# A change to a kernel

A Trainium2 kernel in Tile. Each change is traced through the code before it is run; then its result is given, and at the end why.

## The inputs

From the reference program:

~~~python
D_MODEL = 1024
BATCH = 1
SEQ = 256
DEPTH = 2
ATT_HEADS = 8
ATT_HEAD_DIM = 64
ATT_WIDTH = ATT_HEADS * ATT_HEAD_DIM
POOL_GROUPS = 4
POOL_GROUP_DIM = 64
POOL_WIDTH = POOL_GROUPS * POOL_GROUP_DIM
POOL_WINDOWS = (2, 4, 8, 16)
HGRN_HEADS = 4
HGRN_KEY_DIM = 64
HGRN_VAL_DIM = 64
HGRN_WIDTH = HGRN_HEADS * HGRN_KEY_DIM
MIX_WIDTH = ATT_WIDTH + POOL_WIDTH + HGRN_HEADS * HGRN_VAL_DIM
DILATED_GROUPS = ((128, 1), (512, 4), (2048, 16))
NUM_BUCKETS = 32
MAX_DISTANCE = 1024
HGRN_CHUNK = 64
D_FF = 2816
IN_SPLITS = (ATT_WIDTH, ATT_WIDTH, ATT_WIDTH, POOL_WIDTH,
             HGRN_WIDTH, HGRN_HEADS * HGRN_VAL_DIM, HGRN_WIDTH, HGRN_WIDTH,
             HGRN_HEADS * HGRN_VAL_DIM)
IN_COLS = sum(IN_SPLITS)
EPS = 1e-6
NEG = -1e30
kernel_name = "hybrid_dilated_pool_hgrn2_encoder"
_drawn_inputs = setup_inputs
def setup_inputs(seed: int = 0) -> dict:
    key = jax.random.key(seed)
    ks = jax.random.split(key, 20)
    nrm = lambda k, shape, sc: jax.random.normal(k, shape, jnp.float32) * sc
    return {
        "x": nrm(ks[0], (BATCH, SEQ, D_MODEL), 1.0),
        "ffn1_norm": 1.0 + nrm(ks[1], (DEPTH, D_MODEL), 0.1),
        "ffn1_w_gate": nrm(ks[2], (DEPTH, D_MODEL, D_FF), D_MODEL ** -0.5),
        "ffn1_w_up": nrm(ks[3], (DEPTH, D_MODEL, D_FF), D_MODEL ** -0.5),
        "ffn1_w_down": nrm(ks[4], (DEPTH, D_FF, D_MODEL), D_FF ** -0.5),
        "mix_norm": 1.0 + nrm(ks[5], (DEPTH, D_MODEL), 0.1),
        "w_in": nrm(ks[6], (DEPTH, D_MODEL, IN_COLS), D_MODEL ** -0.5),
        "q_norm": 1.0 + nrm(ks[7], (DEPTH, ATT_HEADS, ATT_HEAD_DIM), 0.1),
        "k_norm": 1.0 + nrm(ks[8], (DEPTH, ATT_HEADS, ATT_HEAD_DIM), 0.1),
        "rel_bias": nrm(ks[9], (NUM_BUCKETS, ATT_HEADS), 0.5),
        "pool_w": nrm(ks[10], (DEPTH, POOL_GROUPS, POOL_GROUP_DIM, POOL_GROUP_DIM), POOL_GROUP_DIM ** -0.5),
        "pool_scale": 1.0 + nrm(ks[11], (DEPTH, POOL_WIDTH), 0.1),
        "hgrn_lb_logits": nrm(ks[12], (2, DEPTH, HGRN_WIDTH), 1.0),
        "hgrn_norm": 1.0 + nrm(ks[13], (DEPTH, HGRN_VAL_DIM), 0.1),
        "w_out": nrm(ks[14], (DEPTH, MIX_WIDTH, D_MODEL), MIX_WIDTH ** -0.5),
        "ffn2_norm": 1.0 + nrm(ks[15], (DEPTH, D_MODEL), 0.1),
        "ffn2_w_gate": nrm(ks[16], (DEPTH, D_MODEL, D_FF), D_MODEL ** -0.5),
        "ffn2_w_up": nrm(ks[17], (DEPTH, D_MODEL, D_FF), D_MODEL ** -0.5),
        "ffn2_w_down": nrm(ks[18], (DEPTH, D_FF, D_MODEL), D_FF ** -0.5),
    }
def setup_inputs(seed=0):
    import zlib
    import numpy as np
    out = dict(_drawn_inputs(seed))
    spreads = {}
    factors = {'q_norm': 4.349, 'k_norm': 4.621}
    for name, (base, spread) in spreads.items():
        noise = np.random.default_rng([zlib.crc32(name.encode()), seed]).standard_normal(out[name].shape)
        drawn = base * np.exp(spread * noise) if base else spread * noise
        out[name] = __import__('jax').numpy.asarray(drawn.astype(out[name].dtype))
    for name, factor in factors.items():
        out[name] = (out[name] * factor).astype(out[name].dtype)
    return out
~~~

## The kernel

This version passes the check below. Parts that the changes do not touch are left out, as marked.

~~~python
from contextlib import ExitStack
import numpy as np
import concourse.bass as bass
import concourse.tile as tile
from concourse import mybir
F32 = mybir.dt.float32
F32R = mybir.dt.float32r
U8 = mybir.dt.uint8
AF = mybir.ActivationFunctionType
ALU = mybir.AluOpType
PSUM = bass.MemoryType.PSUM
DRAM = bass.MemoryType.DRAM
P = 128
D = 1024
T = 256
KC = D // P
DFF = 2816
NB = DFF // 256
DEPTH = 2
EPS = 1e-6
NEG = -1e30
LEVELS = (1, 2, 4, 8, 16)
C_GAIN = 0
C_QG = 48
C_KG = 56
C_PS = 64
C_HN = 68
C_LB = 70
C_PW = 78
N_PRM = C_PW + 512
K_ID = 0
K_BO = 128
N_CST = 256
HALF = 1024
IN_NAMES = ("hq", "q", "k", "zh", "hg", "v")
OUT_NAMES = ("pool", "rec", "a0", "a1")
WIDE = ("q", "k", "zh", "v")
IN_STEPS = [(nm, c) for nm in IN_NAMES for c in range(4 if nm in WIDE else 2)]
ORDER = (
    (
        "c:0 ga c:1 gb c:2 uv c:3 c:4 mm:0 c:5 put:0 mm:1 up:2 ns:q c:6 put:1 mm:2 up:4 c:7 put:2 nq:0 c:8 mm:4 up:8 nq:1 put:4 "
        "c:9 mm:8 up:16 ns:k put:8 c:10 mm:16 up:32 put:16 c:11 nk:0 mm:32 up:64 put:32 c:12 sc:0 nk:1 mm:64 up:128 "
        "c:13 put:64 sc:1 mm:128 join c:14 sc:2 tr:0 tr:1 put:128 band c:15 sc:3 tr:2 tr:3 rec pool c:16 tr:4 tr:5 "
        "rnorm c:17 tr:6 tr:7 c:18 c:19 o:pool pv:0 pv:1 pv:2 o:rec pv:3 o:a0 o:a1 "
    ),
    (
        "c:0 ga c:1 gb c:2 uv c:3 c:4 c:5 mm:0 ns:q put:0 mm:1 up:2 c:6 put:1 mm:2 up:4 c:7 put:2 nq:0 c:8 mm:4 up:8 nq:1 put:4 "
        "c:9 mm:8 up:16 ns:k put:8 c:10 mm:16 up:32 put:16 c:11 nk:0 mm:32 up:64 put:32 c:12 sc:0 nk:1 mm:64 up:128 "
        "c:13 put:64 sc:1 mm:128 join c:14 sc:2 tr:0 tr:1 put:128 band c:15 sc:3 tr:2 tr:3 rec pool c:16 tr:4 tr:5 "
        "rnorm c:17 tr:6 tr:7 c:18 c:19 o:pool pv:0 pv:1 pv:2 o:rec pv:3 o:a0 o:a1 "
    ),
)
LOOK = 4
POOL_HALVES = ((3, 4, 5, 7, 8, 9, 12, 16, 20, 22, 24, 25, 27, 28, 29, 31), (2, 5, 6, 7, 8, 12, 16, 18, 19, 20, 21, 23, 24, 25, 26, 27, 28, 29, 31))
T2 = 10
FFN_HALVES = 6 * NB
IN_HALVES = 24
OUT_HALVES = 8
N_HALVES = DEPTH * (2 * FFN_HALVES + IN_HALVES + OUT_HALVES)
class Trunk:
    def __init__(self, ctx, tc, x_in, xt_in, wall, prm_in, rel_in, cst_in, cst2_in, msk_in, band_in, y_out):
        self.tc, self.nc = tc, tc.nc
        self.wall, self.y_out = wall, y_out
        nc = self.nc
        pool = lambda name, bufs=1, **k: ctx.enter_context(tc.tile_pool(name=name, bufs=bufs, **k))
        self.cp = pool("const")
        self.stg = pool("stage", 4)
        self.whl = pool("whl", LOOK + 1)
        self.xp = pool("xp")
        self.wk = pool("wk", 2)
        self.mx = pool("mx")
        self.pg = pool("pg", 4, space=PSUM)
        self.py = pool("py", 4, space=PSUM)
        self.dr = pool("dr", space=DRAM)
        self.stage_t, self.split_t = {}, {}
        self.n_dma = 0
        self.n_split = 0
        self.cur = 0
        self.pending = None
        self.x = self.cp.tile([P, 2, D], F32, name="x")
        self.prm = self.cp.tile([P, N_PRM], F32, name="prm")
        self.cst = self.cp.tile([P, N_CST], F32, name="cst")
        self.msk = self.cp.tile([P, 2 * len(LEVELS), 64], U8, name="msk")
        self.ones = self.cp.tile([P, P], F32, name="ones")
        self.bias = self.cp.tile([P, 2, 8, T], F32, name="bias")
        self.lbc = self.cp.tile([P, 3, 4], F32, name="lbc")
        self.band = self.cp.tile([P, 4, 2, T], F32, name="band")
        self.qgs = self.cp.tile([P, 8], F32, name="qgs")
        self.xt0 = self.bias[:, 0]
        self.cp.tile([P, 16], F32, name="pad0")
        xr = xt_in.rearrange("p (k t) -> p k t", k=KC)
        nc.scalar.dma_start(self.prm[:, 0:C_PW], prm_in[:, 0:C_PW])
        w0 = self.stage_t[0] = self.stg.tile([P, HALF], F32, tag="stage", name="stage")
        self.n_dma = 1
        for j in range(4):
            if j < 2:
                q = slice(j * HALF // 2, (j + 1) * HALF // 2)
                nc.sync.dma_start(w0[:, q], wall[0][:, q])
            nc.sync.dma_start(self.xt0[:, 2 * j:2 * j + 2, :], xr[:, 2 * j:2 * j + 2, :])
        self.feed_dma(2)
        self.prm_in, self.cst_in = prm_in, cst_in
        self.ident = self.cst[:, K_ID:K_ID + P]
        nc.scalar.dma_start(self.ident, cst_in[:, K_ID:K_ID + P])
        nc.scalar.dma_start(self.x, x_in.rearrange("p (t d) -> p t d", t=2))
        self.bones = self.cp.tile([P, P], F32R, name="bones")
        cols = self.cp.tile([P, 4], F32, name="cols")
        self.eps, self.one = (cols[:, n:n + 1] for n in range(2))
        nc.vector.memset(self.eps, EPS)
        nc.vector.memset(self.one, 1.0)
        nc.vector.memset(self.ones, 1.0)
        self.rel_in, self.cst2_in, self.msk_in, self.band_in = rel_in, cst2_in, msk_in, band_in
    def feed_dma(self, upto):
        nc = self.nc
        while self.n_dma <= min(upto, N_HALVES - 1):
            t = self.stg.tile([P, HALF], F32, tag="stage", name="stage")
            nc.sync.dma_start(t, self.wall[self.n_dma])
            self.stage_t[self.n_dma] = t
            self.n_dma += 1
    def feed_split(self, upto):
        while self.n_split <= min(upto, N_HALVES - 1):
            self.split_part(self.n_split, 0, HALF)
            self.n_split += 1
    def split_part(self, i, c0, c1):
        nc = self.nc
        self.feed_dma(i)
        if c0 == 0:
            self.split_t[i] = (self.whl.tile([P, HALF], F32R, tag="hi", name="whi"),
                               self.whl.tile([P, HALF], F32R, tag="lo", name="wlo"))
        (hi, lo), st, s = self.split_t[i], self.stage_t[i], slice(c0, c1)
        nc.scalar.activation(hi[:, s], st[:, s], AF.Copy)
        eng = nc.gpsimd if self.on_pool(i) else nc.vector
        eng.tensor_tensor(lo[:, s], st[:, s], hi[:, s].bitcast(F32), op=ALU.subtract)
    def on_pool(self, i):
        l, n = divmod(i, N_HALVES // DEPTH)
        return n - FFN_HALVES in POOL_HALVES[l]
    def ahead(self, i):
        self.feed_dma(i + LOOK + 4)
        self.feed_split(i + LOOK)
    def mm3(self, out, wh, wl, ah, al, start, stop):
        nc = self.nc
        nc.tensor.matmul(out, lhsT=wh, rhs=ah, start=start, stop=False, skip_group_check=True)
        nc.tensor.matmul(out, lhsT=wh, rhs=al, start=False, stop=False, skip_group_check=True)
        nc.tensor.matmul(out, lhsT=wl, rhs=ah, start=False, stop=stop, skip_group_check=True)
    def mm3t(self, out, ah, al, wh, wl, start, stop):
        nc = self.nc
        nc.tensor.matmul(out, lhsT=ah, rhs=wh, start=start, stop=False, skip_group_check=True)
        nc.tensor.matmul(out, lhsT=ah, rhs=wl, start=False, stop=False, skip_group_check=True)
        nc.tensor.matmul(out, lhsT=al, rhs=wh, start=False, stop=stop, skip_group_check=True)
    def half(self, i, n):
        hi, lo = self.split_t[i]
        v = lambda t: t.rearrange("p (k c) -> p k c", k=n)
        return v(hi), v(lo)
    def late_turn(self):
        if self.pending is not None:
            self.pending()
            self.pending = None
    def gate_up(self, i0, gu, mid=None):
        for q in range(4):
            if q == 1:
                self.late_turn()
            if q == 2 and mid is not None:
                mid()
            self.ahead(i0 + q)
            wh, wl = self.half(i0 + q, 2)
            for tt in range(2):
                s = slice(tt * P, tt * P + P)
                for kk in range(2):
                    k = 2 * q + kk
                    self.mm3t(gu[tt], self.xh[:, k, s], self.xl[:, k, s], wh[:, kk, :], wl[:, kk, :],
                              start=(k == 0), stop=(k == KC - 1))
    def proj_pair(self, i0, accs, mid=None):
        self.ahead(i0)
        ws = [self.half(i0 + n, KC) for n in range(4)]
        order = [(kc, n) for kc in range(4) for n in range(4)] + [(kc, n) for n in range(4) for kc in range(4, KC)]
        for kc, n in order:
            if (kc, n) == (2, 0):
                self.late_turn()
            if (kc, n) == (KC - 1, 1) and mid is not None:
                mid()
            wh, wl = ws[n]
            self.mm3(accs[n // 2][:, n % 2, :], wh[:, kc, :], wl[:, kc, :], self.xh[:, kc, :], self.xl[:, kc, :],
                     start=(kc == 0 and n % 2 == 0), stop=(kc == KC - 1 and n % 2 == 1))
    def proj_half(self, i, acc, c):
        self.ahead(i)
        wh, wl = self.half(i, KC)
        for kc in range(KC):
            self.mm3(acc[:, c, :], wh[:, kc, :], wl[:, kc, :], self.xh[:, kc, :], self.xl[:, kc, :],
                     start=(kc == 0 and c == 0), stop=(kc == KC - 1 and c == 1))
    def wide_half(self, i, accs, c):
        self.ahead(i)
        wh, wl = self.half(i, 2)
        for tt in range(2):
            s = slice(tt * P, tt * P + P)
            for kk in range(2):
                k = 2 * c + kk
                self.mm3t(accs[tt], self.xh[:, k, s], self.xl[:, k, s], wh[:, kk, :], wl[:, kk, :],
                          start=(k == 0), stop=(k == KC - 1))
    def down(self, i, ys, ah, al, first, last, mid=None, post=None):
        for dh in range(2):
            self.ahead(i + dh)
# ... lines 201 to 210 left out
    def t2(self, name, dt=F32):
        return self.wk.tile([P, 2, T], dt, tag="t2", name=name, bufs=T2)
    def split(self, src):
        hi, lo = self.t2("hi", F32R), self.t2("lo", F32R)
        self.nc.scalar.activation(hi, src, AF.Copy)
        self.nc.vector.tensor_tensor(lo, src, hi.bitcast(F32), op=ALU.subtract)
        return hi, lo
    def new_xt(self):
        self.xh = self.xp.tile([P, KC, T], F32R, tag="xh", name="xh")
        self.xl = self.xp.tile([P, KC, T], F32R, tag="xl", name="xl")
        self.ss = self.wk.tile([P, 64], F32, tag="ss", name="ss", bufs=2)[:, 0:4]
        self.xps = {}
    def parts(self, stage, k, src):
        nc = self.nc
        g = self.prm[:, C_GAIN + stage * 8 + k:C_GAIN + stage * 8 + k + 1]
        nc.scalar.activation(self.xh[:, k, :], src, AF.Copy, scale=g)
        nc.vector.scalar_tensor_tensor(self.xl[:, k, :], src, g, self.xh[:, k, :].bitcast(F32),
                                       op0=ALU.mult, op1=ALU.subtract)
    def squares(self, stage, dh, tt):
        nc = self.nc
        sq = self.t2("sq").rearrange("p a t -> p (a t)")
        n = 2 * dh + tt
        nc.scalar.activation(sq, self.x[:, tt, dh * 512:dh * 512 + 512], AF.Square, accum_out=self.ss[:, n:n + 1])
        if n == 3 and stage % 3 != 2:
            self.tables = self.tc.keep_in_program_order(
                nc.scalar.preload_act_table_set("natural_log_exp_and_others"))
    def turn(self, stage, dh, tt):
        nc = self.nc
        for j in range(4):
            k = 4 * dh + j
            if tt == 0 and j % 2 == 0:
                self.xps[k // 2] = self.pg.tile([P, 2, T], F32, tag="g", name="xps")
            nc.tensor.transpose(self.xps[k // 2][:, j % 2, tt * P:tt * P + P], self.x[:, tt, k * P:k * P + P], self.ident)
        if tt == 1:
            for k in range(4 * dh, 4 * dh + 4):
                self.parts(stage, k, self.xps[k // 2][:, k % 2, :])
    def rms(self, rows=False):
        nc = self.nc
        rc = self.rc = self.wk.tile([P, 2], F32, tag="rc", name="rc", bufs=2)
# ... lines 250 to 253 left out
        if rows:
            dg = self.wk.tile([P, 2, P], F32, tag="dg", name="dg", bufs=1)
            for tt in range(2):
                nc.vector.tensor_scalar(dg[:, tt, :], self.ident, rc[:, tt:tt + 1], None, op0=ALU.mult)
            ps = self.pg.tile([P, 512], F32, tag="g", name="rps")
            nc.tensor.matmul(ps[:, 0:T], lhsT=self.ones, rhs=dg.rearrange("p a t -> p (a t)"), start=True, stop=True)
            self.r = self.wk.tile([P, T], F32, tag="r", name="r", bufs=1)
            nc.scalar.activation(self.r, ps[:, 0:T], AF.Copy)
    def rb(self):
        return self.r[:, None, :].to_broadcast([P, 2, T])
    def ffn(self, stage, post):
        nc = self.nc
        i0 = self.cur
        seq = []
        for b in range(NB):
            seq += [("g", b), ("g+", b)]
            if b:
                seq.append(("d", b - 1))
        seq.append(("d", NB - 1))
        idx = {s: i0 + 2 * n for n, s in enumerate(seq)}
        hs = {}
        ys = None
        for b in range(NB):
            if b == min(4, NB - 1) and stage == 0:
                self.setup(silu)
            gu = [self.pg.tile([P, 512], F32, tag="g", name="gu") for _ in range(2)]
            self.gate_up(idx["g", b], gu, mid=turn if b == 1 else None)
            if b == 0:
                self.rms()
            g2 = self.t2("g2")
            h = self.t2("h")
            for tt in range(2):
                r = self.rc[:, tt:tt + 1]
                silu = nc.scalar.activation(g2[:, tt, :], gu[tt][:, 0:256], AF.Silu, scale=r)
                nc.vector.scalar_tensor_tensor(h[:, tt, :], gu[tt][:, 256:512], r, g2[:, tt, :], op0=ALU.mult, op1=ALU.mult)
            def turn(h=h, b=b):
                hp = self.pg.tile([P, 2, T], F32, tag="g", name="hp")
                for f in range(2):
                    for tt in range(2):
                        nc.tensor.transpose(hp[:, f, tt * P:tt * P + P], h[:, tt, f * P:f * P + P], self.ident)
                hs[b] = self.split(hp)
            if b == 0:
                ys = [self.py.tile([P, 512], F32, tag="y", name="ya") for _ in range(4)]
            else:
                self.down(idx["d", b - 1], ys, *hs[b - 1], first=(b == 1), last=False, mid=turn)
        nxt = self.xt_hook(stage)
        nxt()
        self.down(idx["d", NB - 1], ys, *hs[NB - 1], first=False, last=True,
                  post=lambda dh, tt: self.add(ys[2 * dh + tt], 0.5, dh, tt, post))
        self.cur = i0 + FFN_HALVES
    def xt_hook(self, stage):
        return self.new_xt if stage < 5 else (lambda: None)
    def add(self, y, by, dh, tt, post):
        s = self.x[:, tt, dh * 512:dh * 512 + 512]
        self.nc.vector.scalar_tensor_tensor(s, y, by, s, op0=ALU.mult, op1=ALU.add)
        post(dh, tt)
    def to_stage(self, stage):
        def post(dh, tt):
            self.squares(stage, dh, tt)
            if (dh, tt) == (1, 1):
                self.pending = lambda: self.turn(stage, dh, tt)
            else:
                self.turn(stage, dh, tt)
        return post
    def out_part(self, dh, tt):
        yr = self.y_out.rearrange("p (t d) -> p t d", t=2)
        s = slice(dh * 512, dh * 512 + 512)
        self.nc.sync.dma_start(yr[:, tt, s], self.x[:, tt, s])
    def setup(self, after):
        nc = self.nc
        cst2 = self.mx.tile([32, 1024], F32, tag="dw", name="cst2", bufs=2)
        rel = self.mx.tile([32, 8], F32, tag="rel", name="rel")
        mskf = self.mx.tile([P, 2 * len(LEVELS), 64], F32, tag="Kp", name="mskf", bufs=2)
        with self.tc.issue_after(after.ins):
            nc.scalar.dma_start(cst2, self.cst2_in)
            nc.scalar.dma_start(rel, self.rel_in)
            nc.scalar.dma_start(self.cst[:, K_BO:], self.cst_in[:, K_BO:])
            nc.scalar.dma_start(self.prm[:, C_PW:], self.prm_in[:, C_PW:])
            nc.scalar.dma_start(mskf, self.msk_in.rearrange("p (l c) -> p l c", c=64))
            nc.scalar.dma_start(self.band, self.band_in.rearrange("p (g s t) -> p g s t", g=4, s=2))
        nc.vector.tensor_copy(self.msk, mskf)
        nc.vector.tensor_copy(self.bones, self.cst[:, K_BO:K_BO + P])
        ps = self.pg.tile([P, 512], F32, tag="g", name="bps")
        nc.tensor.matmul(ps[0:8, :], lhsT=rel, rhs=cst2[:, 0:512], start=True, stop=True)
        brow = self.mx.tile([8, 512], F32, tag="dw", name="brow", bufs=2)
        nc.vector.scalar_tensor_tensor(brow, ps[0:8, :], -1.0, cst2[0:8, 512:1024], op0=ALU.mult, op1=ALU.subtract)
        dr = self.dr.tile([8, 512], F32, name="drow")
        nc.gpsimd.dma_start(dr, brow)
        skew = self.dr.tile([P, 8, 512], F32, name="skew")
        a, b = dr[:, :], skew[:, :, :]
        nc.gpsimd.dma_start(skew, bass.AP(tensor=a.tensor, offset=a.offset, ap=[[0, P], [512, 8], [1, 512]]))
        for qt in range(2):
            src = bass.AP(tensor=b.tensor, offset=b.offset + 255 - 128 * qt, ap=[[8 * 512 - 1, P], [512, 8], [1, 256]])
            nc.gpsimd.dma_start(self.bias[:, qt], src)
        nc.vector.scalar_tensor_tensor(self.qgs, self.prm[:, C_QG:C_QG + 8], -0.125, self.prm[:, C_KG:C_KG + 8],
                                       op0=ALU.mult, op1=ALU.mult)
    def lower_bounds(self):
        nc = self.nc
        l0 = self.prm[:, C_LB:C_LB + 4]
        l1 = self.prm[:, C_LB + 4:C_LB + 8]
        tl = lambda n: self.mx.tile([P, 4], F32, tag="lb" + n, name="lb" + n)
# ... lines 355 to 374 left out
    def mixer(self, l):
        nc = self.nc
        mx, pg, py = self.mx, self.pg, self.py
        i0 = self.cur
        o0 = i0 + IN_HALVES
        V = {}
        def tl(tag, shape, dt=F32, **k):
            return mx.tile(shape, dt, tag=tag, name=tag, **k)
        def bank(name):
            return pg.tile([P, 2, T], F32, tag="g", name=name)
        def gates_evac(ga, gb):
            fl = V["fl"] = tl("dw", [P, 4, T], bufs=2)
            nc.vector.tensor_tensor(fl[:, 0:2, :], ga, self.rb(), op=ALU.mult)
            nc.vector.tensor_tensor(fl[:, 2:4, :], gb, self.rb(), op=ALU.mult)
        def gates_a():
            fl = V["fl"]
            ta = V["ta"] = tl("dw", [P, 4, T], bufs=2)
            nc.scalar.activation(ta, fl, AF.Abs)
            nc.scalar.activation(ta, ta, AF.Exp, scale=-1.0)
            nc.scalar.activation(ta, ta, AF.Ln, bias=self.one)
            nc.vector.scalar_tensor_tensor(ta, fl, 0.0, ta, op0=ALU.min, op1=ALU.subtract)
# ... lines 396 to 409 left out
        def hq_evac(acc):
            q = V["q"] = tl("q", [P, 4, T])
            r = self.r[0:64, None, 0:T].to_broadcast([64, 2, T])
            r2 = self.r[64:128, None, 0:T].to_broadcast([64, 2, T])
            nc.vector.tensor_tensor(q[0:64, 0:4:2, :], acc[0:64], r, op=ALU.mult)
            nc.vector.tensor_tensor(q[64:128, 1:4:2, :], acc[64:128], r2, op=ALU.mult)
            nc.scalar.activation(q[64:128, 0:4:2, :], q[0:64, 0:4:2, :], AF.Copy)
            nc.scalar.activation(q[0:64, 1:4:2, :], q[64:128, 1:4:2, :], AF.Copy)
        def lev_init():
            q, k, f = V["q"], V["k"], V["tot", 1].rearrange("p (h t) -> p h t", h=4)
            U = V["U"] = tl("U", [P, 4, T])
            W = V["W"] = tl("W", [P, 4, T])
            a, b = slice(0, 64), slice(64, 128)
            nc.scalar.activation(W[a], k[a], AF.Copy)
            nc.scalar.activation(U[b], k[b], AF.Copy)
            nc.vector.tensor_tensor(U[a], q[a], f[a], op=ALU.mult)
            nc.vector.tensor_tensor(W[b], q[b], f[b], op=ALU.mult)
            V["tots"] = tl("dw", [P, 4 * T], bufs=2)
        def lev_up(m):
            n = 2 * T // m
            o = 4 * T - 4 * n
            old = V["tot", m // 2].rearrange("p (n c) -> p n c", c=2)
            for nm, c in (("U", 1), ("W", 0)):
                t = V[nm].rearrange("p h t -> p (h t)").rearrange("p (n c) -> p n c", c=m)[:, :, c * m // 2:(c + 1) * m // 2]
                nc.vector.tensor_tensor(t, t, old[:, :, 1 - c:2 - c].to_broadcast([P, 4 * T // m, m // 2]), op=ALU.mult)
            if m < 128:
                new = V["tot", m] = V["tots"][:, o:o + 2 * n]
                nc.vector.tensor_tensor(new[:, :, None], old[:, :, 0:1], old[:, :, 1:2], op=ALU.mult)
        def lev_mm(m):
            if m == 0:
                ps = V["ps", m] = [py.tile([P, 512], F32, tag="y", name="lev")]
            else:
                ps = V["ps", m] = [py.tile([P, 512], F32, tag="y", name="lev") for _ in range(2)]
                U, W = V["U"], V["W"]
# ... lines 444 to 465 left out
        def lev_put(m):
# ... lines 467 to 469 left out
            if m == 0:
                V["A"] = tl("A", [P, 8, 64])
                nc.scalar.activation(f(V["A"]), ps[0], AF.Copy)
            elif m < 32:
                for d in range(2):
                    n = 2 * LEVELS.index(m) + d
                    nc.vector.copy_predicated(V["A"], self.msk[:, n, None, :].to_broadcast([P, 8, 64]), v(ps[d]))
            elif m == 32:
                for d in range(2):
                    for e in range(2):
                        p, c = slice(e * 64 + d * 32, e * 64 + d * 32 + 32), slice((1 - d) * 32, (1 - d) * 32 + 32)
                        nc.scalar.activation(V["A"][p, :, c], v(ps[d])[p, :, c], AF.Copy)
            elif m == 64:
                V["Ad"] = tl("Ad", [P, 8, P])
                for d in range(2):
                    p, c = slice(d * 64, d * 64 + 64), slice((1 - d) * 64, (1 - d) * 64 + 64)
                    nc.scalar.activation(V["Ad"][p, :, c], v(ps[d])[p], AF.Copy)
            else:
                V["Ao"] = tl("Kp", [P, 8, P], bufs=2)
                for d in range(2):
                    nc.scalar.activation(f(V["Ao"][:, 4 * d:4 * d + 4]), ps[d], AF.Copy)
        def lev_join():
            for e in range(2):
                p = slice(e * 64, e * 64 + 64)
                nc.vector.tensor_copy(V["Ad"][p, :, p], V["A"][p])
        def rec_mm():
            ops = V["ops"] = bank("ops")
            vh = V["vh"]
            for hp in range(2):
                for e in range(2):
                    h = 2 * hp + e
                    for tb in range(2):
                        for n, sb in enumerate((tb, 1 - tb)):
                            A = V["Ad"][:, 2 * h + tb, :] if sb == tb else V["Ao"][:, 4 * sb + h, :]
                            nc.tensor.matmul(ops[e * 64:e * 64 + 64, hp, tb * P:tb * P + P],
                                             lhsT=vh[:, sb, h * 64:h * 64 + 64], rhs=A,
                                             start=(hp == 0 and tb == 0 and n == 0),
                                             stop=(hp == 1 and tb == 1 and n == 1), skip_group_check=True)
        def head_rs(sq, tag):
            ps = pg.tile([P, 512], F32, tag="g", name="hss")
            f = lambda t: t.rearrange("p a t -> p (a t)")
            hi, lo = self.split(sq)
            nc.tensor.matmul(ps, lhsT=self.bones, rhs=f(hi), start=True, stop=False)
            nc.tensor.matmul(ps, lhsT=self.bones, rhs=f(lo), start=False, stop=True)
            rs = self.t2(tag)
            rf = rs.rearrange("p a t -> p (a t)")
            nc.scalar.activation(rf, ps, AF.Ln, scale=1.0 / 64, bias=self.eps)
            nc.scalar.activation(rf, rf, AF.Exp, scale=-0.5)
            return rs
        def rec_norm():
            ops = V["ops"]
            sq = self.t2("sq")
            nc.scalar.activation(sq, ops, AF.Square)
            rs = head_rs(sq, "rrs")
            nc.vector.tensor_tensor(rs, rs, ops, op=ALU.mult)
            nc.vector.scalar_tensor_tensor(rs, rs, self.prm[:, C_HN + l:C_HN + l + 1], V["hg"],
                                           op0=ALU.mult, op1=ALU.mult)
            V["yrec"] = self.split(rs)
        def hg_evac(acc):
            hg = V["hg"] = tl("hg", [P, 2, T])
            t = self.t2("hgt")
            nc.vector.tensor_tensor(hg, acc, self.rb(), op=ALU.mult)
            nc.scalar.activation(t, hg, AF.Abs)
            nc.scalar.activation(t, t, AF.Exp, scale=-1.0)
            nc.scalar.activation(t, t, AF.Ln, bias=self.one)
            nc.vector.scalar_tensor_tensor(t, hg, 0.0, t, op0=ALU.min, op1=ALU.subtract)
            nc.scalar.activation(t, t, AF.Exp)
            nc.vector.tensor_tensor(hg, hg, t, op=ALU.mult)
        def qk_evac(which, accs):
            ss = V["ss" + which] = tl("hs", [P, 2, 8], bufs=2)
            for tt in range(2):
                z = V["z" + which, tt] = self.t2("z" + which).rearrange("p a t -> p (a t)")
                nc.scalar.activation(z, accs[tt], AF.Copy, scale=self.rc[:, tt:tt + 1])
                sq = self.t2("sq").rearrange("p a t -> p (a t)")
                nc.scalar.activation(sq, z, AF.Square)
                nc.vector.tensor_reduce(ss[:, tt, :], sq.rearrange("p (h c) -> p h c", c=64), axis=mybir.AxisListType.X, op=ALU.add)
            nc.scalar.activation(ss, ss, AF.Ln, scale=1.0 / 64, bias=self.eps)
            nc.scalar.activation(ss, ss, AF.Exp, scale=-0.5)
        def qk_scale(which):
            for tt in range(2):
                z = V["z" + which, tt].rearrange("p (h c) -> p h c", c=64)
                nc.vector.tensor_tensor(z, z, V["ss" + which][:, tt, :, None].to_broadcast([P, 8, 64]), op=ALU.mult)
        def qk_turn(which, j):
            H, L = (V[nm + which] if j else V.setdefault(nm + which, tl(nm + which, [P, 4, T], F32R)) for nm in "HL")
            tp = bank("tp")
            for n in range(2):
                for tt in range(2):
                    c = (2 * j + n) * P
                    nc.tensor.transpose(tp[:, n, tt * P:tt * P + P], V["z" + which, tt][:, c:c + P], self.ident)
            s = slice(2 * j, 2 * j + 2)
            if which == "k":
                nc.scalar.activation(H[:, s, :], tp, AF.Copy)
                nc.vector.tensor_tensor(L[:, s, :], tp, H[:, s, :].bitcast(F32), op=ALU.subtract)
                return
            for n in range(2):
                i = 2 * j + n
                g = self.qgs[:, 4 * l + i:4 * l + i + 1]
                nc.scalar.activation(H[:, i, :], tp[:, n, :], AF.Copy, scale=g)
                nc.vector.scalar_tensor_tensor(L[:, i, :], tp[:, n, :], g, H[:, i, :].bitcast(F32),
                                               op0=ALU.mult, op1=ALU.subtract)
        def tok_evac(dst, accs):
            for tt in range(2):
                nc.scalar.activation(dst[:, tt, :], accs[tt], AF.Copy, scale=self.rc[:, tt:tt + 1])
        def att_scores(hp):
            sc = [bank("sc") for _ in range(2)]
            for qt in range(2):
                s = slice(qt * P, qt * P + P)
                for n, (a, b) in enumerate(("HH", "HL", "LH")):
                    for e in range(2):
                        p = slice(e * 64, e * 64 + 64)
                        nc.tensor.matmul(sc[e][:, qt, :], lhsT=V[a + "q"][p, hp, s], rhs=V[b + "k"][p, hp, :],
                                         start=(qt == 0 and n == 0), stop=(qt == 1 and n == 2), skip_group_check=True)
            for e in range(2):
                softmax(2 * hp + e, sc[e])
        def softmax(h, sc):
            pt = V["P", h] = self.t2("P")
            st = tl("st", [P, 8], bufs=3)
# ... lines 587 to 595 left out
        def att_tr(h):
            pt = V["P", h]
            tp = py.tile([P, 2, T], F32, tag="y", name="tp")
            for kt in range(2):
                for qt in range(2):
                    nc.tensor.transpose(tp[:, kt, qt * P:qt * P + P], pt[:, qt, kt * P:kt * P + P], self.ident)
            pT = V["PT", h] = self.t2("PT")
            nc.scalar.activation(pT, tp, AF.Copy)
# ... lines 604 to 616 left out
        def pool_band():
            ps = bank("pbs")
            for j in range(2):
                for st in range(2):
                    for e in range(2):
                        g = 2 * j + e
                        nc.tensor.matmul(ps[e * 64:e * 64 + 64, j, :], lhsT=V["uh"][:, st, g * 64:g * 64 + 64],
                                         rhs=self.band[:, g, st, :], start=(j == 0 and st == 0), stop=(j == 1 and st == 1),
                                         skip_group_check=True)
            pm = V["pm"] = tl("pm", [P, 2, T])
            nc.scalar.activation(pm, ps, AF.Copy)
# ... lines 628 to 639 left out
        ga, gb = bank("ga"), bank("gb")
        self.proj_pair(i0, (ga, gb), mid=lambda: self.rms(rows=True))
# ... lines 642 to 653 left out
        def take(n):
            nm, c = IN_STEPS[n]
            wide = nm in WIDE
            if c == 0:
                acc[nm] = [pg.tile([P, 512], F32, tag="g", name=nm) for _ in range(2)] if wide else bank(nm)
            (self.wide_half if wide else self.proj_half)(i0 + 4 + n, acc[nm], c)
            if c == (3 if wide else 1):
                ev[nm](acc[nm])
        ys = []
        def out(nm):
            n = OUT_NAMES.index(nm)
            if n == 0:
                ys.extend(py.tile([P, 512], F32, tag="y", name="wo") for _ in range(4))
            src = V["yatt", int(nm[1])] if nm[0] == "a" else V["y" + nm]
            last = n == len(OUT_NAMES) - 1
            if last:
                self.new_xt()
            post = lambda dh, tt: self.add(ys[2 * dh + tt], 1.0, dh, tt, self.to_stage(3 * l + 2))
            self.down(o0 + 2 * n, ys, *src, first=n == 0, last=last, post=post if last else None)
        do = {
            "c": take, "ga": gates_a, "gb": gates_b, "uv": lev_init, "up": lev_up, "mm": lev_mm,
            "put": lev_put, "join": lev_join, "band": pool_band, "pool": pool_out, "ns": qk_scale, "nq": lambda j: qk_turn("q", j),
            "nk": lambda j: qk_turn("k", j), "sc": att_scores, "tr": att_tr, "pv": att_pv, "rec": rec_mm,
            "rnorm": rec_norm, "o": out,
        }
        for step in ORDER[l].split():
            nm, _, arg = step.partition(":")
            do[nm](*([int(arg) if arg.isdigit() else arg] if arg else []))
        self.cur = o0 + OUT_HALVES
    def body(self):
        nc = self.nc
        self.new_xt()
        for j in range(4):
            if j < 2:
                self.split_part(0, j * HALF // 2, (j + 1) * HALF // 2)
            for k in (2 * j, 2 * j + 1):
                self.parts(0, k, self.xt0[:, k, :])
        self.n_split = 1
        self.feed_split(2)
        for dh in range(2):
            for tt in range(2):
                self.squares(0, dh, tt)
        for l in range(DEPTH):
            self.ffn(3 * l, self.to_stage(3 * l + 1))
            self.mixer(l)
            self.ffn(3 * l + 2, self.to_stage(3 * l + 3) if l + 1 < DEPTH else self.out_part)
def trunk_kernel(tc, *aps):
    with ExitStack() as ctx:
        ctx.enter_context(tc.manual_schedule(engines={mybir.EngineType.SP}))
        Trunk(ctx, tc, *aps).body()
def _cols(w):
    n = w.shape[1] // P
    return w.reshape(KC, P, n, P).transpose(2, 1, 0, 3).reshape(n, P, HALF)
def _wides(w):
    return w.reshape(4, 2, P, 512).transpose(0, 2, 1, 3).reshape(4, P, HALF)
def _pairs(g, u):
    v = lambda w: w.reshape(4, 2, P, NB, 256).transpose(3, 0, 2, 1, 4)
    return np.concatenate([v(g), v(u)], axis=-1).reshape(4 * NB, P, HALF)
def _rows(w):
    n = w.shape[0] // 256
    return w.reshape(n, 2, P, 2, 512).transpose(0, 3, 2, 1, 4).reshape(2 * n, P, HALF)
def _in_order():
    a = np.arange
    part = lambda o: a(o, o + 256)
    ff, fb = part(2304), part(2560)
    gates = np.concatenate([np.concatenate([ff[64 * h:64 * h + 64], fb[64 * h:64 * h + 64]]) for h in range(4)])
    cols = dict(q=a(0, 512), k=a(512, 1024), v=a(1024, 1536), zh=np.concatenate([part(1536), part(2048)]), hq=part(1792), hg=part(2816))
    return [("gates", gates)] + [(n, cols[n]) for n in IN_NAMES]
def _out_order():
    a = np.arange
    rows = dict(a0=a(0, 256), a1=a(256, 512), pool=a(512, 768), rec=a(768, 1024))
    return np.concatenate([rows[n] for n in OUT_NAMES])
def _pack(inp):
    wall = np.empty((N_HALVES, P, HALF), np.float32)
    n = 0
    def put(a):
        nonlocal n
        wall[n:n + len(a)] = a
        n += len(a)
    for l in range(DEPTH):
        for part in ("ffn1", "mix", "ffn2"):
            if part == "mix":
                for nm, cols in _in_order():
                    put((_wides if nm in WIDE else _cols)(inp["w_in"][l][:, cols]))
                put(_rows(inp["w_out"][l][_out_order()]))
                continue
            gu = _pairs(inp[part + "_w_gate"][l], inp[part + "_w_up"][l])
            d = _rows(inp[part + "_w_down"][l])
            for b in range(NB):
                put(gu[4 * b:4 * b + 4])
                if b:
                    put(d[2 * b - 2:2 * b])
            put(d[2 * NB - 2:])
    prm = np.zeros((P, N_PRM), np.float32)
    for l in range(DEPTH):
        for s, nm in enumerate(("ffn1_norm", "mix_norm", "ffn2_norm")):
            c = C_GAIN + (3 * l + s) * 8
            prm[:, c:c + 8] = inp[nm][l].reshape(8, P).T
        prm[:, C_QG + 4 * l:C_QG + 4 * l + 4] = inp["q_norm"][l].reshape(4, P).T
        prm[:, C_KG + 4 * l:C_KG + 4 * l + 4] = inp["k_norm"][l].reshape(4, P).T
        prm[:, C_PS + 2 * l:C_PS + 2 * l + 2] = inp["pool_scale"][l].reshape(2, P).T
        prm[0:64, C_HN + l] = inp["hgrn_norm"][l]
        prm[64:128, C_HN + l] = inp["hgrn_norm"][l]
        for h in range(4):
            prm[0:64, C_LB + 4 * l + h] = inp["hgrn_lb_logits"][0, l, 64 * h:64 * h + 64]
            prm[64:128, C_LB + 4 * l + h] = inp["hgrn_lb_logits"][1, l, 64 * h:64 * h + 64]
        for n_ in range(2):
            c = C_PW + (2 * l + n_) * P
            prm[0:64, c:c + 64] = inp["pool_w"][l, 2 * n_]
            prm[64:128, c + 64:c + 128] = inp["pool_w"][l, 2 * n_ + 1]
    x = np.ascontiguousarray(inp["x"][0].reshape(2, P, D).transpose(1, 0, 2).reshape(P, 2 * D))
    xt = np.ascontiguousarray(inp["x"][0].T.reshape(KC, P, T).transpose(1, 0, 2).reshape(P, KC * T))
    return x, xt, wall, prm
def _constants():
    cst = np.zeros((P, N_CST), np.float32)
    cst[:, K_ID:K_ID + P] = np.eye(P)
    cst[0:64, K_BO:K_BO + 64] = 1.0
    cst[64:128, K_BO + 64:K_BO + 128] = 1.0
    t, s = np.arange(T)[None, :], np.arange(T)[:, None]
    band = np.zeros((P, 4, 2, T), np.float32)
    for g, win in enumerate((2, 4, 8, 16)):
        lo, hi = np.clip(t - win // 2, 0, T), np.clip(t + win - win // 2, 0, T)
        w = ((s >= lo) & (s < hi)) / (hi - lo) - (s == t)
        band[:, g] = w.astype(np.float32).reshape(2, P, T).transpose(1, 0, 2)
    rel = np.arange(511) - 255
    n = np.abs(rel)
    large = 8 + (np.log(np.maximum(n, 1) / 8.0) / np.log(128.0) * 8).astype(np.int64)
    buck = np.where(rel > 0, 16, 0) + np.where(n < 8, n, np.minimum(large, 15))
    cnt = (n <= 64).astype(int) + (rel % 4 == 0) + (rel % 16 == 0)
    cst2 = np.zeros((32, 1024), np.float32)
    cst2[buck, np.arange(511)] = 1.0
    cst2[:8, 512:1023] = np.where(cnt > 0, np.log(np.maximum(cnt, 1)), NEG)
    s, t = np.arange(P)[:, None] % 64, np.arange(64)[None, :]
    same = lambda m: s // (2 * m) == t // (2 * m)
    msk = np.stack([same(m) & (s // m != t // m) & ((s < t) if d == 0 else (s > t)) for m in LEVELS for d in range(2)], 1)
    return cst, cst2, msk.astype(np.float32).reshape(P, 2 * len(LEVELS) * 64), band.reshape(P, 8 * T)
def kernel(**inputs):
    import concourse.bacc as bacc
    from concourse.bass_utils import run_bass_kernel_spmd
    inp = {k: np.asarray(v) for k, v in inputs.items()}
    x, xt, wall, prm = _pack(inp)
    cst, cst2, msk, band = _constants()
    arrays = dict(x=x, x_t=xt, w_all=wall, params=prm, rel=np.ascontiguousarray(inp["rel_bias"]), cst=cst, cst2=cst2, msk=msk, band=band)
    nc = bacc.Bacc("TRN2", target_bir_lowering=False, num_devices=1)
    args = [nc.dram_tensor(n, a.shape, mybir.dt.from_np(a.dtype), kind="ExternalInput").ap() for n, a in arrays.items()]
    args.append(nc.dram_tensor("y_t", (P, 2 * D), F32, kind="ExternalOutput").ap())
    with tile.TileContext(nc) as tc:
        trunk_kernel(tc, *args)
    r = run_bass_kernel_spmd(nc, [arrays], core_ids=[0])
    y = r.results[0]["y_t"].reshape(P, 2, D).transpose(1, 0, 2).reshape(1, T, D)
    return np.ascontiguousarray(y)
~~~

## The check

Each version is built for the chip and then run in the instruction-level simulator with its race detector on. The run must end, and the outputs must be finite and agree with the reference within bounds. A version can fail by a data race, a semaphore race, a deadlock, NaN or inf, wrong values, a read of memory that it has not written, or a refusal by the build. The simulator fills memory that was never written with NaN and refuses most reads of bytes that still belong to an earlier tile. Tile gives a tile its slot at its first write; tiles of one tag take their slots in the order in which the code first writes them, while other ready work may be reordered; a deadlock over slots is found when the kernel is built.

## Change 1, to the kernel above

~~~diff
--- before.py
+++ after.py
@@ -38,27 +38,27 @@
 IN_STEPS = [(nm, c) for nm in IN_NAMES for c in range(4 if nm in WIDE else 2)]
 ORDER = (
     (
-        "c:0 ga c:1 gb c:2 uv c:3 c:4 mm:0 c:5 put:0 mm:1 up:2 ns:q c:6 put:1 mm:2 up:4 c:7 put:2 nq:0 c:8 mm:4 up:8 nq:1 put:4 "
-        "c:9 mm:8 up:16 ns:k put:8 c:10 mm:16 up:32 put:16 c:11 nk:0 mm:32 up:64 put:32 c:12 sc:0 nk:1 mm:64 up:128 "
-        "c:13 put:64 sc:1 mm:128 join c:14 sc:2 tr:0 tr:1 put:128 band c:15 sc:3 tr:2 tr:3 rec pool c:16 tr:4 tr:5 "
-        "rnorm c:17 tr:6 tr:7 c:18 c:19 o:pool pv:0 pv:1 pv:2 o:rec pv:3 o:a0 o:a1 "
+        "c:0 ga c:1 gb c:2 uv c:3 c:4 mm:0 c:5 put:0 mm:1 up:2 ns:q c:6 put:1 c:7 mm:2 up:4 nq:0 c:8 put:2 nq:1 c:9 mm:4 up:8 ns:k put:4 "
+        "c:10 mm:8 up:16 put:8 nk:0 c:11 nk:1 c:12 mm:16 up:32 put:16 sc:0 c:13 mm:32 up:64 put:32 sc:1 "
+        "c:14 mm:64 up:128 put:64 sc:2 tr:0 c:15 mm:128 put:128 join tr:1 sc:3 c:16 rec rn1 tr:2 band c:17 rn2 tr:3 tr:4 pool c:18 tr:5 tr:6 "
+        "c:19 tr:7 o:pool pv:0 pv:1 o:rec pv:2 pv:3 o:a0 o:a1 "
     ),
     (
-        "c:0 ga c:1 gb c:2 uv c:3 c:4 c:5 mm:0 ns:q put:0 mm:1 up:2 c:6 put:1 mm:2 up:4 c:7 put:2 nq:0 c:8 mm:4 up:8 nq:1 put:4 "
-        "c:9 mm:8 up:16 ns:k put:8 c:10 mm:16 up:32 put:16 c:11 nk:0 mm:32 up:64 put:32 c:12 sc:0 nk:1 mm:64 up:128 "
-        "c:13 put:64 sc:1 mm:128 join c:14 sc:2 tr:0 tr:1 put:128 band c:15 sc:3 tr:2 tr:3 rec pool c:16 tr:4 tr:5 "
-        "rnorm c:17 tr:6 tr:7 c:18 c:19 o:pool pv:0 pv:1 pv:2 o:rec pv:3 o:a0 o:a1 "
+        "c:0 ga c:1 gb c:2 uv c:3 c:4 c:5 mm:0 ns:q put:0 c:6 mm:1 up:2 put:1 nq:0 c:7 c:8 mm:2 up:4 nq:1 c:9 put:2 mm:4 up:8 ns:k "
+        "c:10 put:4 nk:0 c:11 mm:8 up:16 put:8 nk:1 c:12 sc:0 c:13 mm:16 up:32 put:16 sc:1 c:14 mm:32 up:64 put:32 "
+        "sc:2 tr:0 c:15 mm:64 up:128 put:64 tr:1 sc:3 c:16 mm:128 put:128 join tr:2 band c:17 rec rn1 tr:3 tr:4 pool c:18 rn2 tr:5 tr:6 "
+        "c:19 tr:7 o:pool pv:0 pv:1 o:rec pv:2 pv:3 o:a0 o:a1 "
     ),
 )
 LOOK = 4
 POOL_HALVES = ((3, 4, 5, 7, 8, 9, 12, 16, 20, 22, 24, 25, 27, 28, 29, 31), (2, 5, 6, 7, 8, 12, 16, 18, 19, 20, 21, 23, 24, 25, 26, 27, 28, 29, 31))
-T2 = 10
+T2 = 16
 FFN_HALVES = 6 * NB
 IN_HALVES = 24
 OUT_HALVES = 8
 N_HALVES = DEPTH * (2 * FFN_HALVES + IN_HALVES + OUT_HALVES)
 class Trunk:
-    def __init__(self, ctx, tc, x_in, xt_in, wall, prm_in, rel_in, cst_in, cst2_in, msk_in, band_in, y_out):
+    def __init__(self, ctx, tc, x_in, wall, prm_in, rel_in, cst_in, cst2_in, msk_in, band_in, y_out):
         self.tc, self.nc = tc, tc.nc
         self.wall, self.y_out = wall, y_out
         nc = self.nc
@@ -76,7 +76,8 @@
         self.n_dma = 0
         self.n_split = 0
         self.cur = 0
-        self.pending = None
+        self.pending = self.then = None
+        self.look = LOOK
         self.x = self.cp.tile([P, 2, D], F32, name="x")
         self.prm = self.cp.tile([P, N_PRM], F32, name="prm")
         self.cst = self.cp.tile([P, N_CST], F32, name="cst")
@@ -86,22 +87,22 @@
         self.lbc = self.cp.tile([P, 3, 4], F32, name="lbc")
         self.band = self.cp.tile([P, 4, 2, T], F32, name="band")
         self.qgs = self.cp.tile([P, 8], F32, name="qgs")
-        self.xt0 = self.bias[:, 0]
-        self.cp.tile([P, 16], F32, name="pad0")
-        xr = xt_in.rearrange("p (k t) -> p k t", k=KC)
+        xr = x_in.rearrange("p (t d) -> p t d", t=2)
+        self.ident = self.cst[:, K_ID:K_ID + P]
+        nc.scalar.dma_start(self.ident, cst_in[:, K_ID:K_ID + P])
         nc.scalar.dma_start(self.prm[:, 0:C_PW], prm_in[:, 0:C_PW])
         w0 = self.stage_t[0] = self.stg.tile([P, HALF], F32, tag="stage", name="stage")
         self.n_dma = 1
-        for j in range(4):
-            if j < 2:
-                q = slice(j * HALF // 2, (j + 1) * HALF // 2)
-                nc.sync.dma_start(w0[:, q], wall[0][:, q])
-            nc.sync.dma_start(self.xt0[:, 2 * j:2 * j + 2, :], xr[:, 2 * j:2 * j + 2, :])
+        for dh in range(2):
+            s = slice(dh * 512, dh * 512 + 512)
+            for tt in range(2):
+                nc.sync.dma_start(self.x[:, tt, s], xr[:, tt, s])
+            if dh == 0:
+                for j in range(2):
+                    q = slice(j * HALF // 2, (j + 1) * HALF // 2)
+                    nc.sync.dma_start(w0[:, q], wall[0][:, q])
         self.feed_dma(2)
         self.prm_in, self.cst_in = prm_in, cst_in
-        self.ident = self.cst[:, K_ID:K_ID + P]
-        nc.scalar.dma_start(self.ident, cst_in[:, K_ID:K_ID + P])
-        nc.scalar.dma_start(self.x, x_in.rearrange("p (t d) -> p t d", t=2))
         self.bones = self.cp.tile([P, P], F32R, name="bones")
         cols = self.cp.tile([P, 4], F32, name="cols")
         self.eps, self.one = (cols[:, n:n + 1] for n in range(2))
@@ -135,7 +136,7 @@
         return n - FFN_HALVES in POOL_HALVES[l]
     def ahead(self, i):
         self.feed_dma(i + LOOK + 4)
-        self.feed_split(i + LOOK)
+        self.feed_split(i + self.look)
     def mm3(self, out, wh, wl, ah, al, start, stop):
         nc = self.nc
         nc.tensor.matmul(out, lhsT=wh, rhs=ah, start=start, stop=False, skip_group_check=True)
@@ -154,12 +155,16 @@
         if self.pending is not None:
             self.pending()
             self.pending = None
+            self.look = min(self.look + 1, LOOK)
     def gate_up(self, i0, gu, mid=None):
         for q in range(4):
             if q == 1:
                 self.late_turn()
             if q == 2 and mid is not None:
                 mid()
+            if q == 3 and self.then is not None:
+                self.then()
+                self.then, self.look = None, LOOK
             self.ahead(i0 + q)
             wh, wl = self.half(i0 + q, 2)
             for tt in range(2):
@@ -274,8 +279,10 @@
         hs = {}
         ys = None
         for b in range(NB):
-            if b == min(4, NB - 1) and stage == 0:
-                self.setup(silu)
+            if b == 3 and stage == 0:
+                self.setup_loads(silu)
+            if b == 6 and stage == 0:
+                self.setup()
             gu = [self.pg.tile([P, 512], F32, tag="g", name="gu") for _ in range(2)]
             self.gate_up(idx["g", b], gu, mid=turn if b == 1 else None)
             if b == 0:
@@ -319,11 +326,11 @@
         yr = self.y_out.rearrange("p (t d) -> p t d", t=2)
         s = slice(dh * 512, dh * 512 + 512)
         self.nc.sync.dma_start(yr[:, tt, s], self.x[:, tt, s])
-    def setup(self, after):
+    def setup_loads(self, after):
         nc = self.nc
         cst2 = self.mx.tile([32, 1024], F32, tag="dw", name="cst2", bufs=2)
         rel = self.mx.tile([32, 8], F32, tag="rel", name="rel")
-        mskf = self.mx.tile([P, 2 * len(LEVELS), 64], F32, tag="Kp", name="mskf", bufs=2)
+        mskf = self.mx.tile([P, 2 * len(LEVELS), 64], F32, tag="Kp", name="mskf")
         with self.tc.issue_after(after.ins):
             nc.scalar.dma_start(cst2, self.cst2_in)
             nc.scalar.dma_start(rel, self.rel_in)
@@ -331,6 +338,10 @@
             nc.scalar.dma_start(self.prm[:, C_PW:], self.prm_in[:, C_PW:])
             nc.scalar.dma_start(mskf, self.msk_in.rearrange("p (l c) -> p l c", c=64))
             nc.scalar.dma_start(self.band, self.band_in.rearrange("p (g s t) -> p g s t", g=4, s=2))
+        self.later = cst2, rel, mskf
+    def setup(self):
+        nc = self.nc
+        cst2, rel, mskf = self.later
         nc.vector.tensor_copy(self.msk, mskf)
         nc.vector.tensor_copy(self.bones, self.cst[:, K_BO:K_BO + P])
         ps = self.pg.tile([P, 512], F32, tag="g", name="bps")
@@ -485,7 +496,7 @@
                     p, c = slice(d * 64, d * 64 + 64), slice((1 - d) * 64, (1 - d) * 64 + 64)
                     nc.scalar.activation(V["Ad"][p, :, c], v(ps[d])[p], AF.Copy)
             else:
-                V["Ao"] = tl("Kp", [P, 8, P], bufs=2)
+                V["Ao"] = tl("Kp", [P, 8, P])
                 for d in range(2):
                     nc.scalar.activation(f(V["Ao"][:, 4 * d:4 * d + 4]), ps[d], AF.Copy)
         def lev_join():
@@ -508,7 +519,7 @@
         def head_rs(sq, tag):
             ps = pg.tile([P, 512], F32, tag="g", name="hss")
             f = lambda t: t.rearrange("p a t -> p (a t)")
-            hi, lo = self.split(sq)
+            hi, lo = sq
             nc.tensor.matmul(ps, lhsT=self.bones, rhs=f(hi), start=True, stop=False)
             nc.tensor.matmul(ps, lhsT=self.bones, rhs=f(lo), start=False, stop=True)
             rs = self.t2(tag)
@@ -516,11 +527,13 @@
             nc.scalar.activation(rf, ps, AF.Ln, scale=1.0 / 64, bias=self.eps)
             nc.scalar.activation(rf, rf, AF.Exp, scale=-0.5)
             return rs
+        def rec_squares():
+            sq = self.t2("sq")
+            nc.scalar.activation(sq, V["ops"], AF.Square)
+            V["osq"] = self.split(sq)
         def rec_norm():
             ops = V["ops"]
-            sq = self.t2("sq")
-            nc.scalar.activation(sq, ops, AF.Square)
-            rs = head_rs(sq, "rrs")
+            rs = head_rs(V["osq"], "rrs")
             nc.vector.tensor_tensor(rs, rs, ops, op=ALU.mult)
             nc.vector.scalar_tensor_tensor(rs, rs, self.prm[:, C_HN + l:C_HN + l + 1], V["hg"],
                                            op0=ALU.mult, op1=ALU.mult)
@@ -674,7 +687,7 @@
             "c": take, "ga": gates_a, "gb": gates_b, "uv": lev_init, "up": lev_up, "mm": lev_mm,
             "put": lev_put, "join": lev_join, "band": pool_band, "pool": pool_out, "ns": qk_scale, "nq": lambda j: qk_turn("q", j),
             "nk": lambda j: qk_turn("k", j), "sc": att_scores, "tr": att_tr, "pv": att_pv, "rec": rec_mm,
-            "rnorm": rec_norm, "o": out,
+            "rn1": rec_squares, "rn2": rec_norm, "o": out,
         }
         for step in ORDER[l].split():
             nm, _, arg = step.partition(":")
@@ -683,23 +696,30 @@
     def body(self):
         nc = self.nc
         self.new_xt()
-        for j in range(4):
-            if j < 2:
-                self.split_part(0, j * HALF // 2, (j + 1) * HALF // 2)
-            for k in (2 * j, 2 * j + 1):
-                self.parts(0, k, self.xt0[:, k, :])
+        idle = self.pg.tile([P, 512], F32, tag="g", name="idle")
+        for _ in range(12):
+            self.nc.tensor.matmul(idle[:, 0:P], lhsT=self.ones, rhs=self.ones, start=True, stop=True)
+        for j in range(2):
+            self.split_part(0, j * HALF // 2, (j + 1) * HALF // 2)
         self.n_split = 1
-        self.feed_split(2)
-        for dh in range(2):
+        for tt in range(2):
+            self.turn(0, 0, tt)
+        self.feed_dma(5)
+        def second():
             for tt in range(2):
-                self.squares(0, dh, tt)
+                self.turn(0, 1, tt)
+        def sums():
+            for dh in range(2):
+                for tt in range(2):
+                    self.squares(0, dh, tt)
+        self.pending, self.then, self.look = second, sums, 0
         for l in range(DEPTH):
             self.ffn(3 * l, self.to_stage(3 * l + 1))
             self.mixer(l)
             self.ffn(3 * l + 2, self.to_stage(3 * l + 3) if l + 1 < DEPTH else self.out_part)
 def trunk_kernel(tc, *aps):
     with ExitStack() as ctx:
-        ctx.enter_context(tc.manual_schedule(engines={mybir.EngineType.SP}))
+        ctx.enter_context(tc.manual_schedule(engines={mybir.EngineType.SP, mybir.EngineType.PE}))
         Trunk(ctx, tc, *aps).body()
 def _cols(w):
     n = w.shape[1] // P
@@ -762,8 +782,7 @@
             prm[0:64, c:c + 64] = inp["pool_w"][l, 2 * n_]
             prm[64:128, c + 64:c + 128] = inp["pool_w"][l, 2 * n_ + 1]
     x = np.ascontiguousarray(inp["x"][0].reshape(2, P, D).transpose(1, 0, 2).reshape(P, 2 * D))
-    xt = np.ascontiguousarray(inp["x"][0].T.reshape(KC, P, T).transpose(1, 0, 2).reshape(P, KC * T))
-    return x, xt, wall, prm
+    return x, wall, prm
 def _constants():
     cst = np.zeros((P, N_CST), np.float32)
     cst[:, K_ID:K_ID + P] = np.eye(P)
@@ -791,9 +810,9 @@
     import concourse.bacc as bacc
     from concourse.bass_utils import run_bass_kernel_spmd
     inp = {k: np.asarray(v) for k, v in inputs.items()}
-    x, xt, wall, prm = _pack(inp)
+    x, wall, prm = _pack(inp)
     cst, cst2, msk, band = _constants()
-    arrays = dict(x=x, x_t=xt, w_all=wall, params=prm, rel=np.ascontiguousarray(inp["rel_bias"]), cst=cst, cst2=cst2, msk=msk, band=band)
+    arrays = dict(x=x, w_all=wall, params=prm, rel=np.ascontiguousarray(inp["rel_bias"]), cst=cst, cst2=cst2, msk=msk, band=band)
     nc = bacc.Bacc("TRN2", target_bir_lowering=False, num_devices=1)
     args = [nc.dram_tensor(n, a.shape, mybir.dt.from_np(a.dtype), kind="ExternalInput").ap() for n, a in arrays.items()]
     args.append(nc.dram_tensor("y_t", (P, 2 * D), F32, kind="ExternalOutput").ap())
~~~

### Trace

1. The hunks in order.
- ORDER: both layers get a new step order, and `rnorm` becomes `rn1` and `rn2`. This touches tags "g", "y" and "t2".
- `T2` goes from 10 to 16, 2048 B per slot.
- `x_t` goes from the signature, `_pack`, `arrays` and the loads. `pad0` goes. `x` is loaded in four slices on SP.
- `self.look` and `self.then` are new. `gate_up` runs `then` at q == 3.
- `setup` is divided: loads at b == 3, compute at b == 6.
- Tag "Kp" drops from two buffers to one.
- `head_rs` takes a ready split pair, and `rec_squares` is new.
- `body` gains 12 idle matmuls, transposes x on the PE, and defers squares.
- `manual_schedule` now covers PE as well as SP.

Left out in whole or part: `att_pv`, `down`, `gates_b`, `lev_mm`, `lev_put`, `lower_bounds`, `pool_out`, `rms`, `softmax`, and lines of `mixer` itself. Nothing is assumed about what those parts hold beyond what printed callers show.

2. Arguments. `arrays` now runs x, w_all, params, rel, cst, cst2, msk, band, then y_t is appended. The signature is `x_in, wall, prm_in, rel_in, cst_in, cst2_in, msk_in, band_in, y_out`. Nine match nine, and no printed line still reads `xt0`.

3. Who writes what the start reads? `idle` reads `self.ones`, filled by `nc.vector.memset(self.ones, 1.0)` in the constructor. `turn(0, 0, tt)` reads x columns 0..511 and `ident`. The SP loop writes x[:, tt, 0:512] at dh 0, and ACT's queue loads `ident`. `parts` reads gains in prm columns 0..47, inside `prm[:, 0:C_PW]`. The second turn reads x columns 512..1023, loaded at dh 1. All are covered, with the dependencies tracked per tile. The idle bank is never read, so its NaN-free content does not matter.

4. "g" slots at the start. idle is tile 1, xps[0] and xps[1] are 2 and 3. gu[0] takes the fourth slot and gu[1] takes idle's, after its matmuls. At q == 1 `second` needs xps[2] and xps[3]: they take the slots of xps[0] and xps[1], whose last readers are the `parts` calls for k = 0..3. Live: gu 2 + xps 2 = 4. q = 0 and 1 read xh for k = 0..3, and q = 2 and 3 read k = 4..7, written in `second`. No element of xh is read early.

5. Does `look = 0` leave a half unsplit? n_split is 1. At q = 0, `feed_split(0)` does nothing and half 0 exists. At q = 1 `late_turn` sets look to 1, so `feed_split(2)` makes 1 and 2. q = 2 makes 3. At q = 3 look is 4 and 4..7 are made; with five whl slots, 5, 6 and 7 replace 0, 1 and 2, whose matmuls were issued at q = 0, 1, 2. Half 3 stays live. Staging DMAs run to 8 at q = 0, then 9, 10, 11; they can wait on SP, but each slot is freed by a split that needs no later DMA. Later `late_turn` calls hold look at min(5, 4) = 4. Closed.

6. Squares. `sums` writes ss columns 0..3 at q == 3 of block 0, and `self.rms()` comes after that `gate_up`. `self.tables` is set at n == 3, stage 0. The first update of x by `add` comes at the end of the FFN. The order is kept.

7. Setup. At b == 3, `silu` is bound from b == 2. cst2, rel and mskf travel through `self.later`. At b == 6 `bps` plus two gu is three banks. cst2 and brow use the two "dw" slots. bias is written before the mixer and no longer doubles as xt0. mskf's last reader is the msk copy, so one "Kp" slot passes to Ao of layer 0, then Ao of layer 1 after `rec`, on the printed users.

8. PE now runs in written order, so the question is whether any tag needs more slots than it has before a release that is later on the PE. Levels first, layer 0: mm:0, put:0, mm:1, up:2, put:1, mm:2, up:4, put:2, and so on to mm:128, put:128. Each up:2m follows mm:m. "y" holds at most two lev tiles, with tr adding one at a time. Layer 1 has mm:2 ... put:2 mm:4 ... put:4, also two. put:32 and put:64 precede join; join and put:128 precede rec. The last tr:7 precedes o:pool, which takes all four.

9. "g" in the mixer, layer 0. c:12 holds zh 2, and sc:0 adds 2: four, released by softmax before c:14. nk during zh makes three. From c:14, hg 1 + sc:2 2 = 3. From c:16, v 2; rec's ops makes 3; band's pbs 4, released by the pm copy; rn2's hss again 4, after pbs. Pool follows with ops read out. Layer 1: band 3, then rec 3, then pool with v 2 + ops 1, leaving one bank for `pool_out`; then hss in rn2 makes 4. `pool_out` with two banks at once would block here, but its body is not printed; this stays a residual risk.

10. "t2", where T2 = 10 passed although P and PT alone are eight and rnorm adds three. That older version let PE run pv ahead of waiting work, which frees PT; with PE in order that is gone. Layer 0 now: P/PT reach 8 at sc:3; rn1 adds sq, hi, lo: 11, then 10. rn2 adds rrs and two of yrec: at most 13, then 10. Pool adds perhaps four: 14, then 12. o:pool frees two before pv. Layer 1: 8 + osq 2 + pool about 4 = 14; rn2: 8 + 2 + 2 + 1 + 2 = 15. Sixteen holds on the printed lines.

11. Data for the moved steps. sc:0 follows nq:1 and nk:1 in both layers. band and rec follow c:13, which evacuates zh. rn2 follows c:15 (hg) and rn1 (`V["osq"]`). pv:0 and pv:1 precede o:a0; pv:2 and pv:3 precede o:a1. New xh is made at o:a1, after c:19.

12. Space. Change: +12288 for t2, −4096 for Kp, −64 for pad0, so +8128 B. Printed tiles sum: const 37952, stage 16384, whl 40960, xp 16384, wk about 35392, mx about 51552, total about 198624 of about 212,800 B (the Trainium skill gives about 208 KiB usable under SBUF size). Hidden k, v and zh tiles must fit in about 14 KiB; three of 4096 B would give 210912. This fits, narrowly, and the total cannot be formed exactly.

13. Operand rules. The idle matmul is fp32 into PSUM, 128 columns, one bank. `parts` has one PSUM tensor input, and the gain is a pointer scalar, allowed by the PSUM page of the Trainium skill. `rec_squares` reads PSUM on ACT and writes SBUF. Nothing new touches PSUM from Pool.

14. Weighing. No certain fault was found. The riskiest new access is the in-order PE waiting on t2 and "g" slots in layer 1 between rec and rn2, closed by `T2 = 16` and by counts of at most 15 and 4. Residual risks are a slot deadlock in hidden `pool_out` or `att_pv`, then the space limit. The forecast is a pass.

Verdict before the run: it passes the check (chance of passing: 79 in 100).

### Result

The version passed the check. It also gave the right result on a Trainium2 chip.

## Why change 1 passed

A near version deadlocked:

~~~text
DeadlockException: Deadlock detected!
Tile PT_2840 (needed by I-2841, InstActivation from kernel.py::616) is waiting for a slot of tag 't2' of pool 'wk' (bufs=10); all of that tag's slots are held by PT_2601, PT_2662, PT_2744, PT_2792, PT_2799, PT_2833, hi_2783, lo_2784, yh_2804, yl_2805.
Tile wo_2871 (needed by I-2897, InstMatmult from kernel.py::147) is waiting for a slot of tag 'y' of pool 'py' (bufs=4); all of that tag's slots are held by tp_2835, tp_2862, wo_2869, wo_2870.
Tile whi_2924 (needed by I-2926, InstActivation from kernel.py::131) is waiting for a slot of tag 'hi' of pool 'whl' (bufs=5); all of that tag's slots are held by whi_2759, whi_2812, whi_2844, whi_2875, whi_2893.
[cut]
~~~

From that version to this one:

~~~diff
--- before.py
+++ after.py
@@ -53,5 +53,5 @@
 LOOK = 4
 POOL_HALVES = ((3, 4, 5, 7, 8, 9, 12, 16, 20, 22, 24, 25, 27, 28, 29, 31), (2, 5, 6, 7, 8, 12, 16, 18, 19, 20, 21, 23, 24, 25, 26, 27, 28, 29, 31))
-T2 = 10
+T2 = 16
 FFN_HALVES = 6 * NB
 IN_HALVES = 24
@@ -331,5 +331,5 @@
         cst2 = self.mx.tile([32, 1024], F32, tag="dw", name="cst2", bufs=2)
         rel = self.mx.tile([32, 8], F32, tag="rel", name="rel")
-        mskf = self.mx.tile([P, 2 * len(LEVELS), 64], F32, tag="Kp", name="mskf", bufs=2)
+        mskf = self.mx.tile([P, 2 * len(LEVELS), 64], F32, tag="Kp", name="mskf")
         with self.tc.issue_after(after.ins):
             nc.scalar.dma_start(cst2, self.cst2_in)
@@ -497,5 +497,5 @@
                     nc.scalar.activation(V["Ad"][p, :, c], v(ps[d])[p], AF.Copy)
             else:
-                V["Ao"] = tl("Kp", [P, 8, P], bufs=2)
+                V["Ao"] = tl("Kp", [P, 8, P])
                 for d in range(2):
                     nc.scalar.activation(f(V["Ao"][:, 4 * d:4 * d + 4]), ps[d], AF.Copy)
~~~

The `t2` slots needed when layer 0 reaches `o:pool` are the weak point. `T2 = 16` keeps it right.

The order there is `rn2 tr:3 tr:4 pool c:18 tr:5 tr:6 c:19 tr:7 o:pool pv:0`. Each `att_tr` turns a P into a PT. PTs wait for `pv`, which comes after `o:pool`; the yrec pair waits for `o:rec`, and the pool pair for `o:pool`. So eight PTs plus four split tiles make twelve, before transients.

The near version had `T2 = 10`. Its ten holders are six PTs, `hi_2783, lo_2784, yh_2804, yl_2805`. The hi/lo pair lies between PT_2744 and PT_2792, which fits `rn2` in layer 0. PT_2840, likely from tr:6, gets no slot. Hence tp_2835 and likely tp_2862 are not copied out, and they keep two `y` banks. With wo_2869 and wo_2870 the four are full, so wo_2871 waits. PE follows program order under `manual_schedule`, so `pv`, behind `o:pool`, cannot free a PT. That closes the cycle.

The deciding rule, from the code and the message: the slots must cover every tile live until its reader can issue. The earlier kernel also had `T2 = 10` and `tr:7` before `o:pool`, but left PE to the scheduler; that this protected it is likely, not run.

The trace in hindsight. The forecast was right. Step 10 decided it: it counted `t2` layer by layer and found at most 15, against 16 slots; its figure of 12 after the pool step recounts correctly.

Step 14 puts the riskiest wait "in layer 1 between rec and rn2"; with `T2 = 10` the message's holders fit layer 0, at tr:6, after `rn2` and `pool`.

Step 10's "let PE run pv ahead of waiting work" is a guess. Steps 9, 10 and 12 rest partly on the left-out `pool_out`, `att_pv` and hidden tiles. The result settles the doubts about a `pool_out` or `att_pv` deadlock and about space: the build fits and ends, and the chip gave the right result.

To carry over. When a change puts PE under a fixed program order, count for each tag the tiles whose only freeing reader comes later in that order, and include the PSUM banks that wait for those slots.
